# A change to a kernel

A Trainium2 kernel in raw Bass. Each change is traced through the code before it is run; then its result is given, and at the end why.

## The inputs

From the reference program:

~~~python
D_MODEL = 1024
BATCH = 1
SEQ = 128
DEPTH = 2
DEC_BATCH = 1
DEC_SEQ = 128
PAST_LEN = 128
GRID_W = 64
NORM_EPS = 1e-6
MLA_HEADS = 4
MLA_NOPE = 128
MLA_ROPE = 64
MLA_V = 128
Q_LORA = 384
KV_LORA = 256
ROPE_BASE = 10000.0
MLA_SCALE = (MLA_NOPE + MLA_ROPE) ** -0.5
Q_BLOCK = 128
GDN_HEADS = 4
GDN_DK = 64
GDN_DV = 64
GDN_CONV = 3
GDN_CHUNK = 64
RWKV_HEADS = 4
RWKV_N = 64
RWKV_W_LORA = 64
RWKV_A_LORA = 64
RWKV_G_LORA = 128
RWKV_GN_EPS = 64e-5
N_EXPERTS = 64
TOP_K = 8
N_GROUPS = 8
TOPK_GROUPS = 4
D_EXPERT = 256
D_SHARED = 256
ROUTE_SCALE = 2.5
MOE_BLOCK = 128
MLA_W = MLA_HEADS * MLA_V
GDN_QK = GDN_HEADS * GDN_DK
GDN_W = GDN_HEADS * GDN_DV
RWKV_W = RWKV_HEADS * RWKV_N
MIX_W = MLA_W + GDN_W + RWKV_W
GDN_CONV_CH = 2 * GDN_QK + GDN_W
P_MLA = Q_LORA + KV_LORA + MLA_ROPE
P_GDN = GDN_CONV_CH + GDN_W + 4 * GDN_HEADS
P_RWKV = 3 * RWKV_W + 2 * RWKV_W_LORA + 2 * RWKV_A_LORA + RWKV_G_LORA
P_IN = P_MLA + P_GDN + P_RWKV
~~~

The reference program's inputs, by name, type and shape:

~~~text
x_prompt: float32 [1, 128, 1024]
x_sample: float32 [1, 128, 1024]
cache_mla_ckv: float32 [1, 2, 128, 256]
cache_mla_kpe: float32 [1, 2, 128, 64]
state_gdn: float32 [1, 2, 2, 4, 64, 64]
state_rwkv: float32 [1, 2, 2, 4, 64, 64]
c: float32 [1, 1024]
c_ctx: float32 [1024]
ada_w: float32 [2, 1024, 6144]
ada_b: float32 [2, 6144]
norm1: float32 [2, 1024]
w_in: float32 [2, 1024, 2896]
mla_q_norm: float32 [2, 384]
mla_w_uq: float32 [2, 384, 768]
mla_kv_norm: float32 [2, 256]
mla_w_ukv: float32 [2, 256, 1024]
gdn_conv: float32 [2, 3, 768]
gdn_a_log: float32 [2, 2, 4]
gdn_dt_bias: float32 [2, 2, 4]
gdn_norm: float32 [2, 64]
rwkv_mu_prev: float32 [2, 1152]
rwkv_mu_next: float32 [2, 1152]
rwkv_w0: float32 [2, 2, 256]
rwkv_w2: float32 [2, 2, 64, 256]
rwkv_a0: float32 [2, 2, 256]
rwkv_a2: float32 [2, 2, 64, 256]
rwkv_g2: float32 [2, 128, 256]
rwkv_k_k: float32 [2, 256]
rwkv_k_a: float32 [2, 256]
rwkv_r_k: float32 [2, 4, 64]
rwkv_gn_w: float32 [2, 256]
rwkv_gn_b: float32 [2, 256]
w_out: float32 [2, 1024, 1024]
norm2: float32 [2, 1024]
moe_router: float32 [2, 1024, 64]
moe_bias: float32 [2, 64]
moe_w_gu: float32 [2, 64, 1024, 512]
moe_w_down: float32 [2, 64, 256, 1024]
shared_w_gu: float32 [2, 1024, 512]
shared_w_down: float32 [2, 256, 1024]
norm_f: float32 [1024]
~~~

## The kernel

This version passes the check below. Parts that the changes do not touch are left out, as marked.

~~~python
from contextlib import ExitStack
import numpy as np
import concourse.bass as bass
from concourse import mybir
F32 = mybir.dt.float32
I32 = mybir.dt.int32
BF16 = mybir.dt.bfloat16
F32R = mybir.dt.float32r
U32 = mybir.dt.uint32
ALU = mybir.AluOpType
ACT = mybir.ActivationFunctionType
AX = mybir.AxisListType.X
# ... lines 13 to 15 left out
LAYERS = 2
# ... lines 17 to 21 left out
GRID_W = 64
ROPE_BASE = 10000.0
N = 64
GN_EPS = 64e-5
P_MLA = QL + KVL + ROPE
Z_G = P_MLA
Z_GATE = Z_G + 3 * HEADS * N
Z_AB = Z_GATE + HEADS * N
Z_R = Z_AB + 4 * HEADS
Z_K, Z_V = Z_R + 256, Z_R + 512
Z_WD, Z_AD, Z_GD = Z_R + 768, Z_R + 896, Z_R + 1024
P_IN = Z_R + 1152
ZC = 6
ZW = [512] * 5 + [P_IN - 2560]
EXPERTS = 64
FF = 256
ROUTE_SCALE = 2.5
TOP_K = 8
BIG = 1e30
CAP = 64
PAIRS_MAIN = EXPERTS // 2
# ... lines 43 to 49 stand in the diff
TURNED = T + 2 * PARTS
LEVELS = 6
CONV = 384
SHIFTED = [Z_G + CONV * c for c in range(2)] + [Z_R + CONV * c for c in range(3)]
CONSTS = {}
CW = 0
for _n, _w in [("ident", 128), ("ones", 128), ("tri0", 128), ("tri1", 128), ("strict0", 128), ("strict1", 128),
               ("cen0", 128), ("cen1", 128), ("half0", 1), ("half1", 1),
               ("cos", 64), ("sin", 64), ("before", 64), ("iota", 2 * T + CAP), ("index", 64)] + \
              [(f"level{k}", 128) for k in range(LEVELS)] + [("eye", 64), ("far", 128)]:
    CONSTS[_n] = (CW, _w)
    CW += _w
def constants():
    p, f = np.arange(T)[:, None], np.arange(T)[None, :]
    c = {"ident": p == f, "ones": np.ones((T, T)), "tri0": p <= f, "tri1": p >= f, "strict0": p < f,
         "strict1": p > f, "cen0": (p <= f) * 1.0 - (p < T // 2), "cen1": (p >= f) * 1.0 - (p >= T // 2),
         "half0": p < T // 2, "half1": p >= T // 2}
    half = ROPE // 2
    inv = ROPE_BASE ** (-np.arange(0, half, 2) / half)
    ang = np.stack([(p // GRID_W) * inv[None], (p % GRID_W) * inv[None]], 1)
# ... lines 70 to 73 left out
    c["index"] = 1 + np.arange(EXPERTS)[None, :] + 0 * p
    c["before"] = np.broadcast_to((j < i).reshape(1, 64), (T, 64))
# ... lines 76 to 200 left out
def pieces(l):
# ... lines 202 to 207 left out
    return [(w, i % SLOTS) for i, w in enumerate(p)] + [(w, i % 2) for i, w in enumerate(spare)] + \
        [("router", 2), ("shared", 3)]
SLOTS = 4
# ... lines 211 to 217 left out
def parts_used(l, piece):
    la, j, q = piece[1:]
    before = [(a, b) for a in range(LAYERS) for b in range(3) if (a, b) < (la, j)]
    return sum(len(counted(*p)) for p in before) + counted(la, j).index(q) + 1
# ... lines 222 to 229 left out
def ring_before(l, s):
    return ring_pieces(l - 1, s) + 16 * (EXPERTS // SLOTS + PAIRS_MORE * (s < 2)) if l else 0
def ring_pieces(l, s):
    return ring_in_at(l, max(i for i, p in enumerate(PIECES[l]) if p[1] == s))
DOWN_LAYER = [16 * EXPERTS // SLOTS + 16 * PAIRS_MORE * (s < 2) + 16 * (s == 3) for s in range(SLOTS)]
def build(nc, a, consts, outs):
# ... lines 236 to 241 left out
    with ExitStack() as ctx:
        def sb(name, n, parts=128):
            return ctx.enter_context(nc.sbuf_tensor(name, [parts, n], F32))
        def sem(name):
            return ctx.enter_context(nc.semaphore(name))
        ring = [sb(f"ring{s}", 4096) for s in range(SLOTS)]
# ... lines 248 to 254 left out
        SP = sb("small_params", 3088)
        SM = sb("small", 2196)
        YR = ctx.enter_context(nc.sbuf_tensor("y_parts", [128, 2 * D], F32R))
        OHT = ctx.enter_context(nc.sbuf_tensor("onehot_turned", [128, 4 * T], F32R))
        most = ctx.enter_context(nc.sbuf_tensor("more_blocks", [128, 1 + 2 * MORE], I32))
# ... lines 260 to 377 left out
        down = [v3(W1[:, 2048 * s:2048 * s + 2048], 2) for s in range(SLOTS)]
# ... lines 379 to 388 left out
        for name, w in [("chosen", 128), ("pos", 128), ("cnt", 64), ("actT0", 256), ("actT1", 256),
                        ("oh0", 128), ("oh1", 128), ("parts", 64 * PARTS), ("part_f", 128), ("w_terms", 2 * PARTS), ("actT_0", 256), ("actT_1", 256),
                        ("first", 64), ("over", 64), ("scan", 64), ("slot", 64), ("hold", 64),
# ... lines 392 to 411 left out
        ring_in = [sem(f"ring_in{s}") for s in range(SLOTS)]
        down_in = [sem(f"down_in{s}") for s in range(SLOTS)]
# ... lines 414 to 466 left out
        rows_split = sem("rows_split")
        sh_full = sem("shared_gu_full")
        sh_silu = sem("shared_silu")
        sh_act = sem("shared_act")
        sh_turn = sem("shared_act_turned")
        sh_ready = sem("shared_actT_ready")
        sh_y = sem("shared_y_full")
        cnt_ready = sem("counts_ready")
        oh_ready = sem("onehot_ready")
        xT_full = sem("xT_full")
        xT = {"A": sem("xT_ready_a"), "V": sem("xT_ready_v")}
        g_full = sem("gu_full")
        silu_e = sem("pair_silu")
        act_done = sem("pair_act")
        t_full = sem("act_turned")
        t_ready = sem("turned_ready")
        y_full = sem("y_full")
        hi_ready = sem("y_hi_ready")
        lo_ready = sem("y_lo_ready")
        w_full = sem("slot_weights_full")
# ... lines 487 to 493 stand in the diff
        y_out = sem("y_out")
        narrow_turns = sem("narrow_turns")
        block = ctx.enter_context(nc.Block())
        @block.sync
        def _(sp):
            def chunk(ap):
                return ap.rearrange("a (k p) n -> p (a k) n", p=128)
            def pairs(ap):
                return ap.rearrange("a (p k) n -> p (a k) n", p=128)
            def blocks(ap):
                return ap.rearrange("a (h p k) n -> p (a h) k n", h=2, p=128)
            def whole(ap):
                return ap.rearrange("a (h p k) n -> p (a h) (k n)", h=2, p=128)
            c16 = v3(sm["c16"], 2)
            for g, src in enumerate((a["c_ctx"].rearrange("(a n) -> a n", a=1), a["c"])):
                sp.dma_start(c16[:, g, :], src.rearrange("a (p k) -> p (a k)", p=128)).then_inc(c_in, 16)
            for l in range(LAYERS):
                def piece(i, k, n, src):
                    held = held_by(l, i)
                    slot = PIECES[l][i][1]
# ... lines 514 to 535 left out
                for i, (what, _) in enumerate(PIECES[l]):
# ... lines 537 to 541 left out
                    if what[0] == "ada":
                        la, j, q = what[1:]
                        piece(i, 2, 2048, pairs(a["ada_w"][la:la + 1, :, 2048 * j:2048 * j + 2048])[:, 2 * q:2 * q + 2, :])
                        if l == 0 and i == SLOTS - 1:
# ... lines 546 to 556 left out
                    elif what == "router":
                        sp.wait_ge(mixed, l * 2 + 2)
                        piece(i, 2, 4 * EXPERTS, whole(a["moe_router"][l:l + 1, :, :]))
# ... lines 560 to 565 left out
                base = l * PAIRS_LAYER
# ... lines 567 to 570 left out
                def main_pair(p, u, first):
                    for i in range(2):
                        s = 2 * u + i
                        if first:
                            if s < 3:
                                sp.wait_ge(filled, tiles.filled(l, last_tile([w for w, t in PIECES[l] if t == s][-1])))
                            else:
                                sp.wait_ge(sh_full, l * 2 + 2)
                        elif i == 0:
                            sp.wait_ge(g_full, base + p - 1)
                        sp.nop().then_inc(own_step, 1)
                        load_gu(s, l * EXPERTS + 2 * p + i)
                    for i in range(2):
                        s = 2 * u + i
                        if first and s == 3:
                            sp.wait_ge(sh_y, l + 1)
                        elif not first and i == 0:
                            sp.wait_ge(y_full, base + p - 1)
                        sp.nop().then_inc(own_step, 1)
                        load_down(s, l * EXPERTS + 2 * p + i)
                for u in range(2):
                    main_pair(u, u, True)
# ... lines 593 to 595 left out
                with sp.Fori(1, PAIRS_MAIN // 2) as it:
                    for u in range(2):
                        main_pair(2 * it + u, u, False)
                sp.wait_ge(most_ready, l + 1)
                sp.nop().then_inc(own_step, 1)
                more_here = sp.value_load(most[0:1, 0:1], min_val=0, max_val=MORE)
                def more_pair(j, first=False):
                    e = [sp.value_load(most[0:1, bass.ds(2 * j + (1 + s), 1)], min_val=0, max_val=EXPERTS - 1)
                         for s in range(2)]
                    sp.wait_ge(g_full if first else y_full, base + j + (PAIRS_MAIN - first))
                    sp.nop().then_inc(own_step, 1)
                    for s in range(2):
                        load_gu(s, l * EXPERTS + e[s])
                    if first:
                        sp.wait_ge(y_full, base + (PAIRS_MAIN - 1))
                        sp.nop().then_inc(own_step, 1)
                    for s in range(2):
                        load_down(s, l * EXPERTS + e[s])
                def no_more(j, n):
                    sp.wait_ge(y_full, base + j + PAIRS_MAIN)
                    sp.nop().then_inc(own_step, 1)
# ... lines 617 to 634 stand in the diff
                sp.wait_ge(y_ready, g + 1)
                sp.dma_start(dst[0], xo[:, g, :]).then_inc(y_out, 16)
            sp.wait_ge(y_out, 32)
            sp.wait_ge(ckv_out, 32 * LAYERS)
            sp.wait_ge(state_out, 32 * LAYERS)
        @block.tensor
        def _(pe):
            def tile(l, name):
                settled[0] = False
                i = tiles.index[l][name]
                assert i == order[0], name
                order[0] += 1
                if i >= 8:
                    need(l, tiles.order[l][i - 8])
                return P[:, i % 8, :]
            def need(l, name):
                pe.wait_ge(empty[tiles.who[l][name]], tiles.emptied(l, name))
            def turn_narrow(out, src, unit):
                if not settled[0]:
                    pe.nop().then_inc(narrow_turns, 1)
# ... lines 655 to 660 left out
            for l in range(LAYERS):
# ... lines 662 to 1166 left out
                w = v3(piece("router")[:, 0:KD * EXPERTS], KD)
                for g in range(2):
                    b = tile(l, ("route", g))
                    need(l, ("h2", g, 1))
                    for k in range(KD):
                        last = mm(b[:, 0:EXPERTS], hT[:, k, 128 * g:128 * g + 128], w[:, k, :], k == 0, k == KD - 1)
# ... lines 1173 to 1198 left out
                pe.wait_ge(down_in[3], l * DOWN_LAYER[3] + 16)
# ... lines 1200 to 1214 left out
                base = l * PAIRS_LAYER
                turned_oh = v3(P[:, tb, 512 - 2 * TURNED:512], 2)
                def gather(i, n, free=None):
                    pe.wait_ge(oh_ready, n + 1)
                    if free is not None:
                        pe.wait_ge(lo_ready, 2 * free)
                    pe.nop().then_inc(narrow_turns, 1)
                    for k in range(KD):
                        for q, part in enumerate((rows_hi, rows_mid, rows_lo)):
                            for g in range(2):
                                last = pe.matmul(P[:, xy[k // 4], 128 * (k % 4):128 * (k % 4) + 128],
                                                 part[:, g, 128 * k:128 * k + 128], oh[i][:, g, :],
                                                 start=q == 0 and g == 0, stop=q == 2 and g == 1,
                                                 skip_group_check=True)
                    last.then_inc(xT_full, 1)
                def gate_up(i, n, s0, loaded, free=None):
                    for s in range(2):
                        pe.wait_ge(ring_in[s0 + s], loaded[s])
                    for eng in "AV":
                        pe.wait_ge(xT[eng], n + 1)
                    if free is not None:
                        pe.wait_ge(act_done, free)
                    pe.nop().then_inc(narrow_turns, 1)
                    for k in range(KD):
                        for s in range(2):
                            last = pe.matmul(P[64 * s:64 * s + 64, gb, :], xe[i][:, k, 64 * s:64 * s + 64],
                                             v3(ring[s0 + s][:, :], KD)[:, k, :], start=k == 0, stop=k == KD - 1,
                                             skip_group_check=True)
                    last.then_inc(g_full, 1)
                def turn(i, n, free=None):
                    pe.wait_ge(act_done, n + 1)
                    if free is not None:
                        pe.wait_ge(t_ready, free)
                    pe.nop().then_inc(narrow_turns, 1)
                    pe.wait_ge(w_ready, n + 1)
                    for f in range(2):
                        last = pe.transpose(P[:, tb, 128 * f:128 * f + 128], act_[i][:, 128 * f:128 * f + 128], ident)
                    last.then_inc(t_full, 1)
                def turn_onehot(i, n, free=None):
                    pe.wait_ge(oh_ready, n + 1)
                    if free is not None:
                        pe.wait_ge(t_ready, free)
                    pe.nop().then_inc(narrow_turns, 1)
                    for g in range(2):
                        last = mm(turned_oh[:, g, :], oh[i][:, g, :], identw[:, i, g, 0:TURNED], True, True)
                    last.then_inc(w_full, 1)
                def down_proj(i, n, s0, loaded, free=None):
                    for s in range(2):
                        pe.wait_ge(down_in[s0 + s], loaded[s])
                    pe.wait_ge(t_ready, n + 1)
                    if free is not None:
                        for eng in "AV":
                            pe.wait_ge(xT[eng], free)
                    pe.nop().then_inc(narrow_turns, 1)
                    for h in range(2):
                        for f in range(2):
                            for s in range(2):
                                last = pe.matmul(P[64 * s:64 * s + 64, xy[h], :], aeT[i][:, f, 64 * s:64 * s + 64],
# ... lines 1273 to 1301 stand in the diff
                    pe.wait_ge(identb_ready, 1)
                turn_onehot(0, base)
                for u in range(2):
                    main_pair(u, u, 0, first=True)
# ... lines 1306 to 1342 stand in the diff
                return ap[l:l + 1, :].partition_broadcast(128)
            def f(l, name):
                act.wait_ge(filled, tiles.filled(l, name))
                return P[:, tiles.bank(l, name), :]
            def done(ins, name):
                assert tiles.rank[now[0]][name] == cnt[0] + 1 and tiles.who[now[0]][name] == "A", name
                cnt[0] += 1
                ins.then_inc(empty["A"], 1)
            cnt, now = [0], [0]
            c16 = v3(sm["c16"], 2)
            act.dma_start(C[:, 0:128], consts[:, 0:128]).then_inc(ident_in, 16)
            for g, src in enumerate((a["x_prompt"], a["x_sample"])):
                act.dma_start(x[:, g, :], src[0]).then_inc(x_in, 16)
            act.dma_start(bias_rows[0:24, :], a["ada_b"].rearrange("l (m n) -> (l m) n", n=512)).then_inc(adab_in, 16)
            for w, name in enumerate(("norm1", "norm2")):
                act.dma_start(bias_rows[24 + 4 * w:28 + 4 * w, :], a[name].rearrange("l (h n) -> (l h) n", n=512)
                              ).then_inc(adab_in, 16)
            act.wait_ge(zeroed, 1)
            act.activation(sm["rs"][:, 0:1], sm["cT"][:, 4:5], ACT.Silu)
            act.wait_ge(c_in, 32)
# ... lines 1363 to 1366 left out
            for l in range(LAYERS):
# ... lines 1368 to 1625 left out
                def root(first, last, at):
                    act.wait_ge(fin_v, l * 6 + at)
                    nq = sm["nqk"].rearrange("p (g n) -> p g n", g=2)[:, first:last, 0:4]
                    act.activation(nq, nq, ACT.Sqrt).then_inc(fin_a, last - first)
# ... lines 1630 to 1681 left out
                for g in range(2):
                    name = ("route", g)
                    done(act.activation(sm["scores"][:, 64 * g:64 * g + 64], f(l, name)[:, 0:EXPERTS], ACT.Sigmoid), name)
# ... lines 1685 to 1700 left out
                base = l * PAIRS_LAYER
                xy, gb = sh_banks[4:6], tiles.bank(l, ("pos",))
                def x_half(i, n):
                    act.wait_ge(xT_full, n + 1)
                    act.activation(xe[i][:, 0:4, :], v3(P[:, xy[0], :], 4), ACT.Copy).then_inc(xT["A"], 1)
                def silu(i, n):
                    act.wait_ge(g_full, n + 1)
                    act.activation(sg[i], P[:, gb, 0:FF], ACT.Silu).then_inc(silu_e, 1)
                def turned(i, n):
                    act.wait_ge(t_full, n + 1)
                    act.activation(aeT[i], v3(P[:, tb, 0:256], 2), ACT.Copy).then_inc(t_ready, 1)
                turned_oh = v3(P[:, tb, 512 - 2 * TURNED:512], 2)
                def weights(i, n):
                    act.wait_ge(w_full, n + 1)
                    act.activation(ohT[i], turned_oh[:, :, 0:T], ACT.Copy)
                    for s in range(2):
                        half, cols = slice(CAP * s, CAP * s + CAP), slice(T + PARTS * s, T + PARTS * s + PARTS)
                        last = act.activation(v3(moe["w_terms"], 2)[half, :, :], turned_oh[half, :, cols], ACT.Copy,
                                              accum_out=slot_w[half, i:i + 1])
                    act.drain()
                    act.nop().then_inc(w_ready, 1)
                def y_parts(n):
# ... lines 1723 to 1747 stand in the diff
                    weights(0, n)
                    silu(0, n)
                    turned(0, n)
                    y_parts(n)
                def no_more(n):
                    act.drain()
# ... lines 1754 to 1771 stand in the diff
                act.activation(PR[:, 0:D], x[:, g, :], ACT.Square, accum_out=sm["ss"][:, g:g + 1])
                act.drain()
                act.activation(sm["rs"][:, g:g + 1], sm["ss"][:, g:g + 1], ACT.Sqrt, bias=sm["eps"], scale=1.0 / D
                               ).then_inc(rs_ready, 1)
        @block.vector
        def _(dve):
            def f(l, name):
                dve.wait_ge(filled, tiles.filled(l, name))
                return P[:, tiles.bank(l, name), :]
            def done(ins, name):
                assert tiles.rank[now[0]][name] == cnt[0] + 1 and tiles.who[now[0]][name] == "V", name
                cnt[0] += 1
                ins.then_inc(empty["V"], 1)
            def done_both(ins, names):
                for name in names:
                    assert tiles.rank[now[0]][name] == cnt[0] + 1 and tiles.who[now[0]][name] == "V", name
                    cnt[0] += 1
                ins.then_inc(empty["V"], 2)
            def tt(out, p, q, op):
                return dve.tensor_tensor(out, p, q, op)
# ... lines 1792 to 1802 left out
            for l in range(LAYERS):
# ... lines 1804 to 1821 left out
                def take_ada(la, j):
                    name = ("modT", la, j)
                    b = f(l, name)
                    groups = b.rearrange("p (k m h c) -> p m h k c", k=4, m=2, h=2)[:, :, :, :, 0:2]
                    for m in range(2):
                        last = tt(modT[:, la, 2 * j + m, :, :].rearrange("p (h k) g -> p h k g", h=2), groups[:, m, :, :, :],
# ... lines 1828 to 1886 left out
                for blk, g in ((0, 0), (1, None), (2, 1)):
                    if g is None:
# ... lines 1889 to 2187 left out
                def take_pairs(name, g, first, second):
                    for d in range(2):
# ... lines 2190 to 2192 left out
                        for s, (dst, mask) in enumerate(((first, f"strict{d}"), (second, f"tri{d}"))):
# ... lines 2194 to 2278 left out
                for g in range(2):
# ... lines 2280 to 2294 left out
                    tt(w64, w64, cst("before"), ALU.mult)
# ... lines 2296 to 2345 left out
                base = l * PAIRS_LAYER
                sums, xy, gb = sh_banks[0:4], sh_banks[4:6], tiles.bank(l, ("pos",))
                def two(ap):
                    return ap.rearrange("p g (e c) -> p g e c", c=CAP)
                def spread(ap):
                    return ap.rearrange("p g (e a) -> p g e a", a=1).to_broadcast([128, 2, ap.shape[2], CAP])
                def select(i, e):
                    ramp = cst("iota")[:, 0:CAP].rearrange("p (a b c) -> p a b c", a=1, b=1).to_broadcast([128, 2, 2, CAP])
                    tt(two(oh[i]), ramp, spread(pos[:, :, bass.ds(e, 2)]), ALU.is_equal)
                    dve.tensor_copy(identw[:, i, :, T:T + 2 * PARTS], comb_parts[:, :, bass.ds(PARTS * e, 2 * PARTS)])
                    dve.drain()
                    dve.nop().then_inc(oh_ready, 1)
                def x_half(i, n):
                    dve.wait_ge(xT_full, n + 1)
                    dve.tensor_copy(xe[i][:, 4:8, :], v3(P[:, xy[1], :], 4)).then_inc(xT["V"], 1)
                def gated(i, n):
                    dve.wait_ge(w_ready, n + 1)
                    dve.wait_ge(silu_e, n + 1)
                    dve.scalar_tensor_tensor(out=by_chunk(act_[i]), in0=by_chunk_in(P[:, gb, FF:2 * FF]),
                                             scalar=slot_w[:, i:i + 1], in1=by_chunk_in(sg[i]), op0=ALU.mult,
                                             op1=ALU.mult).then_inc(act_done, 1)
                def y_parts(n):
# ... lines 2368 to 2382 stand in the diff
                x_half(0, base)
# ... lines 2384 to 2397 stand in the diff
                        at = dve.value_load(most[0:1, bass.ds(2 * j + (1 + MORE + s), 1)], min_val=0, max_val=NOWHERE)
                        half = slice(CAP * s, CAP * s + CAP)
                        ramp = many(cst("iota")[:, bass.ds(at, CAP)], 2)
                        tt(oh[0][:, :, half], ramp, pos[:, :, bass.ds(e, 1)].to_broadcast([128, 2, CAP]),
                           ALU.is_equal)
                        dve.tensor_copy(identw[:, 0, :, T + PARTS * s:T + PARTS * s + PARTS],
# ... lines 2404 to 2409 stand in the diff
                def no_more(n):
                    dve.drain()
# ... lines 2412 to 2432 stand in the diff
                    dve.drain()
                    tt(x[:, g, :], x[:, g, :], xs[:, g, :], ALU.add)
                    dve.drain()
                    dve.nop().then_inc(x_done, 1)
            dve.wait_ge(normf_in, 16)
            for g in range(2):
                norm(2 * LAYERS, g)
                dve.scalar_tensor_tensor(out=xo[:, g, :], in0=x[:, g, :], scalar=sm["rs"][:, 2 + g:3 + g], in1=normf,
                                         op0=ALU.mult, op1=ALU.mult).then_inc(y_ready, 1)
        @block.gpsimd
        def _(pool):
            pool.memset(sm["eps"], EPS)
            pool.memset(sm["cT"], 0.0).then_inc(zeroed, 1)
            pool.wait_ge(const_in, 16)
            pool.wait_ge(ident_in, 16)
            pool.tensor_copy(identw[:, :, :, 0:T].rearrange("p i g n -> p (i g) n"), many(ident, 4)).then_inc(identb_ready, 1)
            pool.tensor_copy(farb, cst("far"))
            for d in range(2):
                last = pool.tensor_copy(strictb[:, d, :], cst(f"strict{d}"))
            last.then_inc(masks_ready, 1)
            for l in range(LAYERS):
# ... lines 2454 to 2470 left out
                row = {n: moe[n][0:1, :] for n in ("cnt", "first", "over", "scan", "slot", "hold", "hit", "eid", "off",
                                                   "sum")}
                pool.wait_ge(cnt_ready, l + 1)
                pool.nop().then_inc(own_step, 1)
# ... lines 2475 to 2481 left out
                pool.tensor_copy(row["first"], row["over"])
                pool.drain()
                src, dst = row["first"], row["scan"]
                for k in range(6):
                    step = 1 << k
                    pool.tensor_tensor(dst[:, step:], src[:, step:], src[:, 0:EXPERTS - step], ALU.add)
# ... lines 2488 to 2490 left out
                pool.tensor_copy(most[0:1, 0:1], src[:, EXPERTS - 1:EXPERTS])
# ... lines 2492 to 2495 left out
                for c in (1, 2, 3):
# ... lines 2497 to 2501 left out
                    for half in range(2):
                        js = slice(MORE // 2 * half, MORE // 2 * half + MORE // 2)
                        hit = v3(row["hit"], MORE // 2)
                        pool.tensor_tensor(hit, many(row["slot"], MORE // 2),
                                           wide(cst("iota", 1)[:, 1 + js.start:1 + js.stop], EXPERTS), ALU.subtract)
# ... lines 2507 to 2511 left out
                        n = EXPERTS // 2
# ... lines 2513 to 2558 left out
~~~

## The check

Each version is built for the chip and then run in the instruction-level simulator with its race detector on. The run must end, and the outputs must be finite and agree with the reference within bounds. A version can fail by a data race, a semaphore race, a deadlock, NaN or inf, wrong values, a read of memory that it has not written, or a refusal by the build. The simulator fills memory that was never written with NaN and refuses most reads of bytes that still belong to an earlier tile. The race detector takes semaphore waits and drains, with what follows from them, as order. Queue order serves between TensorE's matmuls and transposes, except in the row-tile case below; on another engine it does not order a compute instruction's write after an earlier compute instruction's read, whatever the distance. It also counts as data races, when nothing orders them, two engines on one PSUM bank and 32-partition quadrant, reads included; two matmuls from different row tiles of one tiling mode into one bank and quadrant; and two Pool instructions in which different Q7 cores both read or both write the same 16 partitions, the cores being counted from each operand's start partition. A wait on an engine's compute instruction covers its earlier compute instructions. Most reads of SBUF or PSUM bytes last written under another tensor's name are refused, padding included.

## Change 1, to the kernel above

~~~diff
--- before.py
+++ after.py
@@ -43,7 +43,7 @@
 MORE = TOP_K * 2 * T // CAP
 PAIRS_MORE = MORE // 2
 PAIRS_LAYER = PAIRS_MAIN + PAIRS_MORE
-MORE_STEPS = [(0, 1), (1, 4), (4, PAIRS_MORE)]
+MORE_STEPS = [(1, 4), (4, PAIRS_MORE)]
 NOWHERE = 2 * T
 PARTS = 3
 IDENTW = T + 2 * PARTS + 2
@@ -487,7 +487,7 @@
         w_ready = sem("slot_weights_ready")
         identb_ready = sem("identity_bf16_ready")
         masks_ready = sem("masks_bf16_ready")
-        summed = sem("pairs_summed")
+        summed = [sem(f"pairs_summed{g}") for g in range(2)]
         own_step = sem("own_step")
         normf_in = sem("normf_in")
         y_ready = sem("y_ready")
@@ -617,18 +617,23 @@
                     for s in range(2):
                         sp.nop().then_inc(ring_in[s], 16 * n)
                         sp.nop().then_inc(down_in[s], 16 * n)
-                for j0, j1 in MORE_STEPS:
+                def more_steps(steps):
+                    j0, j1 = steps[0]
                     with sp.If(2 * j0 < more_here):
-                        if j1 == j0 + 1:
-                            more_pair(j0, first=True)
-                        else:
-                            with sp.Fori(j0, j1) as j:
-                                with sp.If(2 * j < more_here):
-                                    more_pair(j)
-                                with sp.Else():
-                                    no_more(j, 1)
+                        with sp.Fori(j0, j1) as j:
+                            with sp.If(2 * j < more_here):
+                                more_pair(j)
+                            with sp.Else():
+                                no_more(j, 1)
+                        if steps[1:]:
+                            more_steps(steps[1:])
                     with sp.Else():
-                        no_more(j0, j1 - j0)
+                        no_more(j0, PAIRS_MORE - j0)
+                with sp.If(0 < more_here):
+                    more_pair(0, first=True)
+                    more_steps(MORE_STEPS)
+                with sp.Else():
+                    no_more(0, PAIRS_MORE)
                 sp.wait_ge(y_full, base + PAIRS_LAYER)
                 sp.nop().then_inc(own_step, 1)
             for g, dst in enumerate((y_prompt, y_sample)):
@@ -1273,29 +1278,36 @@
                                                  down[s0 + s][:, f, 512 * h:512 * h + 512], start=f == 0, stop=f == 1,
                                                  skip_group_check=True)
                     last.then_inc(y_full, 1)
-                def combine(i, n):
+                def no_more(n):
+                    for sm_ in (y_full, g_full, xT_full, w_full, t_full):
+                        pe.nop().then_inc(sm_, n)
+                def combine(i, n, groups=(0, 1), last_of=False, none_left=0):
                     pe.wait_ge(lo_ready, 2 * n + 2)
                     pe.wait_ge(w_ready, n + 1)
                     pe.nop().then_inc(narrow_turns, 1)
-                    for g in range(2):
+                    for g in groups:
                         for h in range(2):
                             for part in (y_hi, y_lo):
                                 last = pe.matmul(P[:, sums[2 * g + h], :], ohT[i][:, g, :], part[:, h, :], start=False,
                                                  stop=True, skip_group_check=True)
-                    return last
-                def main_pair(p, u, it, first=False, final=False):
+                        if last_of:
+                            last.then_inc(summed[g], 1)
+                        if none_left and g == 0:
+                            no_more(none_left)
+                def main_pair(p, u, it, first=False):
                     n = base + p
                     s0 = 2 * u
                     gate_up(u, n, s0, [ring_pieces(l, s) + 16 * (it + 1) for s in (s0, s0 + 1)], None if first and u == 0 else n)
-                    if not (final and u == 1):
-                        gather(1 - u, n + 1, None if first and u == 0 else n)
+                    gather(1 - u, n + 1, None if first and u == 0 else n)
                     turn(u, n, None if first and u == 0 else n)
                     if not (first and u == 0):
                         combine(1 - u, n - 1)
-                    if not (final and u == 1):
-                        turn_onehot(1 - u, n + 1, n + 1)
-                    down_proj(u, n, s0, [l * DOWN_LAYER[s] + 16 * (it + 1) + 16 * (s == 3) for s in (s0, s0 + 1)],
-                              None if final and u == 1 else n + 2)
+                    turn_onehot(1 - u, n + 1, n + 1)
+                    down_proj(u, n, s0, [l * DOWN_LAYER[s] + 16 * (it + 1) + 16 * (s == 3) for s in (s0, s0 + 1)], n + 2)
+                def end_turn(u, n):
+                    combine(1 - u, n - 1, (0,))
+                    turn(u, n, n)
+                    combine(1 - u, n - 1, (1,))
                 pe.wait_ge(rows_split, l * 2 + 2)
                 gather(0, base)
                 if l == 0:
@@ -1306,37 +1318,66 @@
                 with pe.Fori(1, PAIRS_MAIN // 2 - 1) as it:
                     for u in range(2):
                         main_pair(2 * it + u, u, it)
-                for u in range(2):
-                    main_pair(PAIRS_MAIN - 2 + u, u, PAIRS_MAIN // 2 - 1, final=True)
-                combine(1, base + (PAIRS_MAIN - 1)).then_inc(summed, 1)
+                main_pair(PAIRS_MAIN - 2, 0, PAIRS_MAIN // 2 - 1)
                 pe.wait_ge(most_ready, l + 1)
                 pe.nop().then_inc(own_step, 1)
                 more_here = pe.value_load(most[0:1, 0:1], min_val=0, max_val=MORE)
+                end = base + (PAIRS_MAIN - 1)
+                main_gu = [ring_pieces(l, s) + 16 * (PAIRS_MAIN // 2) for s in range(SLOTS)]
+                main_down = [l * DOWN_LAYER[s] + 16 * (PAIRS_MAIN // 2) + 16 * (s == 3) for s in range(4)]
+                gate_up(1, end, 2, main_gu[2:4], end)
+                def more_gu(j):
+                    return [main_gu[s] + 16 * (j + 1) for s in range(2)]
+                def more_down(j):
+                    return [main_down[s] + 16 * (j + 1) for s in range(2)]
                 def more_pair(j):
                     n = base + j + PAIRS_MAIN
                     gather(0, n, n)
                     turn_onehot(0, n, n)
-                    gate_up(0, n, 0, [ring_pieces(l, s) + 16 * (j + 1) + 16 * EXPERTS // SLOTS
-                                      for s in range(2)], n)
+                    gate_up(0, n, 0, more_gu(j), n)
                     turn(0, n, n)
-                    down_proj(0, n, 0, [l * DOWN_LAYER[s] + 16 * (j + 1) + 16 * EXPERTS // SLOTS
-                                        for s in range(2)])
-                    combine(0, n).then_inc(summed, 1)
-                def no_more(n):
-                    for sm_ in (xT_full, w_full, g_full, t_full, y_full, summed):
-                        pe.nop().then_inc(sm_, n)
-                for j0, j1 in MORE_STEPS:
+                    down_proj(0, n, 0, more_down(j))
+                    combine(0, n, last_of=True)
+                def none_summed(n):
+                    for g in range(2):
+                        pe.nop().then_inc(summed[g], n)
+                def more_steps(steps, started=None):
+                    j0, j1 = steps[0]
                     with pe.If(2 * j0 < more_here):
-                        if j1 == j0 + 1:
-                            more_pair(j0)
+                        if started is not None:
+                            combine(0, started, last_of=True)
+                        with pe.Fori(j0, j1) as j:
+                            with pe.If(2 * j < more_here):
+                                more_pair(j)
+                            with pe.Else():
+                                no_more(1)
+                                none_summed(1)
+                        if steps[1:]:
+                            more_steps(steps[1:])
+                    with pe.Else():
+                        none_summed(PAIRS_MORE - j0)
+                        if started is not None:
+                            combine(0, started, last_of=True, none_left=PAIRS_MORE - j0)
                         else:
-                            with pe.Fori(j0, j1) as j:
-                                with pe.If(2 * j < more_here):
-                                    more_pair(j)
-                                with pe.Else():
-                                    no_more(1)
-                    with pe.Else():
-                        no_more(j1 - j0)
+                            no_more(PAIRS_MORE - j0)
+                with pe.If(0 < more_here):
+                    n = end + 1
+                    gather(0, n, end)
+                    turn(1, end, end)
+                    combine(0, end - 1)
+                    turn_onehot(0, n, n)
+                    down_proj(1, end, 2, main_down[2:4], n + 1)
+                    gate_up(0, n, 0, more_gu(0), n)
+                    combine(1, end, (0,), last_of=True)
+                    turn(0, n, n)
+                    combine(1, end, (1,), last_of=True)
+                    down_proj(0, n, 0, more_down(0))
+                    more_steps(MORE_STEPS, end + 1)
+                with pe.Else():
+                    end_turn(1, end)
+                    down_proj(1, end, 2, main_down[2:4])
+                    none_summed(PAIRS_MORE)
+                    combine(1, end, last_of=True, none_left=PAIRS_MORE)
         @block.scalar
         def _(act):
             def row(ap, l):
@@ -1723,25 +1764,23 @@
                     act.wait_ge(y_full, n + 1)
                     for h in range(2):
                         act.activation(y_hi[:, h, :], P[:, xy[h], :], ACT.Copy).then_inc(hi_ready, 1)
-                def main_pair(p, u, final=False):
+                def main_pair(p, u):
                     n = base + p
                     silu(u, n)
-                    if not (final and u == 1):
-                        x_half(1 - u, n + 1)
+                    x_half(1 - u, n + 1)
                     turned(u, n)
-                    if not (final and u == 1):
-                        weights(1 - u, n + 1)
+                    weights(1 - u, n + 1)
                     y_parts(n)
                 x_half(0, base)
                 weights(0, base)
                 with act.Fori(0, PAIRS_MAIN // 2 - 1) as it:
                     for u in range(2):
                         main_pair(2 * it + u, u)
-                for u in range(2):
-                    main_pair(PAIRS_MAIN - 2 + u, u, final=True)
+                main_pair(PAIRS_MAIN - 2, 0)
                 act.wait_ge(most_ready, l + 1)
                 act.nop().then_inc(own_step, 1)
                 more_here = act.value_load(most[0:1, 0:1], min_val=0, max_val=MORE)
+                end = base + (PAIRS_MAIN - 1)
                 def more_pair(j):
                     n = base + j + PAIRS_MAIN
                     x_half(0, n)
@@ -1754,18 +1793,29 @@
                     for sm_ in (xT["A"], w_ready, silu_e, t_ready):
                         act.nop().then_inc(sm_, n)
                     act.nop().then_inc(hi_ready, 2 * n)
-                for j0, j1 in MORE_STEPS:
+                def more_steps(steps):
+                    j0, j1 = steps[0]
                     with act.If(2 * j0 < more_here):
-                        if j1 == j0 + 1:
-                            more_pair(j0)
-                        else:
-                            with act.Fori(j0, j1) as j:
-                                with act.If(2 * j < more_here):
-                                    more_pair(j)
-                                with act.Else():
-                                    no_more(1)
+                        with act.Fori(j0, j1) as j:
+                            with act.If(2 * j < more_here):
+                                more_pair(j)
+                            with act.Else():
+                                no_more(1)
+                        if steps[1:]:
+                            more_steps(steps[1:])
                     with act.Else():
-                        no_more(j1 - j0)
+                        no_more(PAIRS_MORE - j0)
+                with act.If(0 < more_here):
+                    main_pair(PAIRS_MAIN - 1, 1)
+                    silu(0, end + 1)
+                    turned(0, end + 1)
+                    y_parts(end + 1)
+                    more_steps(MORE_STEPS)
+                with act.Else():
+                    silu(1, end)
+                    turned(1, end)
+                    y_parts(end)
+                    no_more(PAIRS_MORE)
             root_table()
             for g in range(2):
                 act.wait_ge(x_done, 2 * LAYERS + (g + 1))
@@ -2368,15 +2418,13 @@
                     for h in range(2):
                         dve.wait_ge(hi_ready, 2 * n + (h + 1))
                         tt(y_lo[:, h, :], P[:, xy[h], :], y_hi[:, h, :], ALU.subtract).then_inc(lo_ready, 1)
-                def main_pair(p, u, final=False):
+                def main_pair(p, u):
                     n = base + p
                     gated(u, n)
-                    if not (final and u == 1):
-                        x_half(1 - u, n + 1)
-                    if not final:
-                        dve.wait_ge(t_full, n + 1)
-                        dve.nop().then_inc(own_step, 1)
-                        select(u, 2 * p + 4)
+                    x_half(1 - u, n + 1)
+                    dve.wait_ge(t_full, n + 1)
+                    dve.nop().then_inc(own_step, 1)
+                    select(u, 2 * p + 4)
                     y_parts(n)
                 select(0, 0)
                 select(1, 2)
@@ -2384,14 +2432,13 @@
                 with dve.Fori(0, PAIRS_MAIN // 2 - 1) as it:
                     for u in range(2):
                         main_pair(2 * it + u, u)
-                for u in range(2):
-                    main_pair(PAIRS_MAIN - 2 + u, u, final=True)
+                end = base + (PAIRS_MAIN - 1)
+                gated(0, end - 1)
+                x_half(1, end)
                 dve.wait_ge(most_ready, l + 1)
                 dve.nop().then_inc(own_step, 1)
                 more_here = dve.value_load(most[0:1, 0:1], min_val=0, max_val=MORE)
-                def more_pair(j):
-                    n = base + j + PAIRS_MAIN
-                    dve.wait_ge(t_full, n)
+                def select_more(j):
                     dve.nop().then_inc(own_step, 1)
                     for s in range(2):
                         e = dve.value_load(most[0:1, bass.ds(2 * j + (1 + s), 1)], min_val=0, max_val=EXPERTS - 1)
@@ -2404,6 +2451,10 @@
                                         comb_parts[:, :, bass.ds(PARTS * e, PARTS)])
                     dve.drain()
                     dve.nop().then_inc(oh_ready, 1)
+                def more_pair(j):
+                    n = base + j + PAIRS_MAIN
+                    dve.wait_ge(t_full, n)
+                    select_more(j)
                     x_half(0, n)
                     gated(0, n)
                     y_parts(n)
@@ -2412,21 +2463,36 @@
                     for sm_ in (oh_ready, xT["V"], act_done):
                         dve.nop().then_inc(sm_, n)
                     dve.nop().then_inc(lo_ready, 2 * n)
-                for j0, j1 in MORE_STEPS:
+                def more_steps(steps):
+                    j0, j1 = steps[0]
                     with dve.If(2 * j0 < more_here):
-                        if j1 == j0 + 1:
-                            more_pair(j0)
-                        else:
-                            with dve.Fori(j0, j1) as j:
-                                with dve.If(2 * j < more_here):
-                                    more_pair(j)
-                                with dve.Else():
-                                    no_more(1)
+                        with dve.Fori(j0, j1) as j:
+                            with dve.If(2 * j < more_here):
+                                more_pair(j)
+                            with dve.Else():
+                                no_more(1)
+                        if steps[1:]:
+                            more_steps(steps[1:])
                     with dve.Else():
-                        no_more(j1 - j0)
-                dve.wait_ge(summed, (l + 1) * (1 + PAIRS_MORE))
-                dve.nop().then_inc(own_step, 1)
-                for g in range(2):
+                        no_more(PAIRS_MORE - j0)
+                with dve.If(0 < more_here):
+                    dve.wait_ge(t_full, end)
+                    select_more(0)
+                    y_parts(end - 1)
+                    gated(1, end)
+                    x_half(0, end + 1)
+                    y_parts(end)
+                    gated(0, end + 1)
+                    y_parts(end + 1)
+                    more_steps(MORE_STEPS)
+                with dve.Else():
+                    y_parts(end - 1)
+                    gated(1, end)
+                    y_parts(end)
+                    no_more(PAIRS_MORE)
+                for g in range(2):
+                    dve.wait_ge(summed[g], (l + 1) * (1 + PAIRS_MORE))
+                    dve.nop().then_inc(own_step, 1)
                     for h in range(2):
                         cols = slice(512 * h, 512 * h + 512)
                         tt(xs[:, g, cols], P[:, sums[2 * g + h], :], gateB[:, g, cols], ALU.mult)
~~~

### Trace

**Step 1. Hunks in diff order.**
- `MORE_STEPS` loses `(0, 1)`.
- `summed` becomes two semaphores.
- SP: the ladder over extra pairs is nested, and skips are merged into `no_more(j0, PAIRS_MORE - j0)`.
- PE: `combine` gains `groups`, `last_of` and `none_left`. `final` goes. Pair 31 is unrolled and overlapped with extra pair 0. Banks `xy`, `gb`, `tb`, `sums`; buffers `oh`, `ohT`, `xe`, `act_`, `aeT`, `y_hi`, `y_lo`.
- ACT and DVE: matching reorder. `select_more` is split out and DVE waits `summed[g]` per group.

**Step 2. Constants.** MORE = 8·2·128/64 = 32, PAIRS_MORE = 16, PAIRS_LAYER = 48. `end` = base+31. The ladder is pair 0 alone, then j = 1..3, then j = 4..15.

**Step 3. Does each `summed[g]` gain 17 per layer?**
- No extras: `none_summed(16)` plus `combine(1, end, last_of=True)` gives 17.
- One extra pair: combine(end) 1, `none_summed(15)`, combine(started) 1, giving 17.
- Four or more steps: 1+1+3+12 = 17, whether the last twelve come from the loop or from `none_summed(12)`.

The nop increments may land before matmul increments in flight, but the sole wait, `(l + 1) * (1 + PAIRS_MORE)`, needs every one of them. The counts close it.

**Step 4. Ring thresholds.** `main_gu[s]` = ring_pieces+256, equal to the old `16 * (it + 1)` at it = 15. `more_gu(0)` = ring_pieces+272, equal to the old expression, since 16·EXPERTS//SLOTS = 256. `main_down[3]` keeps its extra 16. SP's first extra load waits `g_full` at base+31 (gate_up of pair 30 done) and `y_full` at base+31 (down_proj of pair 30 done), so slots 0 and 1 are free. Pair 31 uses slots 2 and 3.

**Step 5. The tail with extras: can it stall?** Let n = end+1.
- PE: gate_up(31), gather(n) waiting `oh_ready` n+1 and `lo_ready` 2·end, turn(31), combine(end-1), turn_onehot(n), down_proj(31) waiting `xT` n+1, gate_up(n), combine(end) group 0, turn(n), combine(end) group 1, down_proj(n).
- DVE: gated(end-1), x_half(end), select_more(0), y_parts(end-1), gated(end), x_half(n), y_parts(end), gated(n), y_parts(n).
- ACT: silu(end), x_half(n), turned(end), weights(n), y_parts(end), silu(n), turned(n), y_parts(n).

`oh_ready`: 2 + 30 selects = base+32, and select_more makes it base+33 = n+1. gather's `lo_ready` comes from y_parts(end-1), which needs only down_proj(30). That matmul needs `xT` end+1, given by x_half(end), ahead of DVE's branch. turn(31) needs gated(end), after y_parts(end-1). down_proj(31) needs both x_halves of n, fed by the gather. combine(end) needs y_parts(end), fed by down_proj(31). turn(n) needs gated(n), whose silu follows gate_up(n). Every wait points backward; no cycle.

**Step 6. PSUM reuse in that tail.**
- `xy`: gather(n) comes after y(end-1) is evacuated. down_proj(31) comes after x(n) is taken. down_proj(n) has no `free`, but gate_up(n) waited `xT` n+1 and combine(end) waited `lo_ready` 2·end+2.
- `gb`: gate_up(n) waits `act_done` ≥ end+1.
- `tb`: one-hot columns start at 512-268 = 244 and overlap the turned columns 0..255. turn_onehot(n) waits `t_ready` ≥ end+1, and turn(n) waits `w_ready` ≥ n+1. Both overlaps are closed.

**Step 7. SBUF reuse.** Is `y_hi` overwritten while combine reads it? ACT's y_parts(m) waits only `y_full` m+1, so combine(m-1) must precede down_proj(m) on PE. It does for m = 31 and for m = n. In `more_steps`, `combine(0, started...)` precedes every later down_proj. The Trainium skill's TensorE page says matmuls start and complete in program order, so the wait covers the earlier reads.
- `oh[0]` and `identw` slot 0: select_more(0) follows `dve.wait_ge(t_full, end)`, behind gather and turn_onehot of pair 30.
- `ohT[0]`: weights(n) waits on turn_onehot(n), after combine(0, end-1).
- `slot_w[:,0]`: turn_onehot(n) waits `t_ready` ≥ end+1, which follows gated(end), hence gated(end-1).
- `sg[0]`: through gate_up(n)'s `act_done`. `act_[0]`: through `t_full`. `aeT[0]`: turn(n) follows down_proj(30).

**Step 8. Tail without extras.** PE: combine(end-1) group 0, turn(31), combine(end-1) group 1, down_proj(31), combine(end). DVE runs y_parts(end-1) before gated(end), matching the first combine. down_proj has no `free`: pair 31's x was taken before down_proj(30), and y(end-1) was evacuated before combine. Fine.

**Step 9. Early nops.** `no_more(none_left)` is issued after group 0's matmuls while group 1 is pending. The Trainium skill's PSUM page warns that a nop increment is no completion signal. The earlier increments of `y_full`, `g_full`, `xT_full`, `w_full` and `t_full` have all landed, because combine's `lo_ready` wait follows them. The printed waiter on the raised `y_full` is SP, which then refills rings; combine reads only `ohT`, `y_hi` and `y_lo`. ACT and DVE skips follow a drain and raise counts only after the last needed evacuation. SP's `no_more(1, 15)` waits `y_full` base+33, reached by down_proj(n), and `no_more(4, 12)` waits base+36. Both are reachable.

**Step 10. Loop trips.** j = 1: PE combines `started`, gathers with `lo_ready` 2n, and `t_ready` ≥ n holds. j = 2 skipped: `no_more(1)` comes after combine(j = 1) waited for evacuation. j = 15 ends at base+48 on every count that rises by one per pair.

**Step 11. Final read.** DVE reads `sums[0]` and `sums[1]` after `summed[0]` while PE may write `sums[2]` and `sums[3]`: different banks, so no collision. `summed[1]` guards the rest. `x_done` for group 0 can now come before group 1's combine ends. Next-layer ACT code that could write `YR` or `OHT` is left out; those are tensors of their own, and PE's next work queues behind combine.

**Step 12. Build matters.** `16 * n` on a nop reaches 256, where 192 was the largest before; the Trainium skill does not state a limit. One semaphore is added; the total is not visible. Nested If/Else inside If already occurred, though with a Fori between.

**Step 13. Weighing.** No printed line leaves a hazard. The riskiest new access is `select_more(0)` overwriting `oh[0]` early, closed by `dve.wait_ge(t_full, end)`. Next is ACT's `y_hi` overwrite, closed by PE's order of combine before down_proj. Remaining doubt lies in the 256 increment and in unseen next-layer writes. The forecast is a pass.

Verdict before the run: it passes the check (chance of passing: 82 in 100).

### Result

The version passed the check.

## Why change 1 passed

A near version failed with a semaphore race:

~~~text
SemaphoreRace: PE (I-4450) increments semaphore 186:y_full from 33 to 48 and is not ordered after SP (I-455)'s wait for it >= 33, which can be met by PE (I-4138) (incremented it to 33) and also by this update: on hardware the wait may pass after either.
~~~

From that version to this one (the hunks that bear on the fault; 2 others are left out):

~~~diff
--- before.py
+++ after.py
@@ -1334,15 +1339,12 @@
                     down_proj(0, n, 0, more_down(j))
                     combine(0, n, last_of=True)
-                def no_more(n):
-                    for sm_ in (y_full, g_full, xT_full, w_full, t_full):
-                        pe.nop().then_inc(sm_, n)
                 def none_summed(n):
                     for g in range(2):
                         pe.nop().then_inc(summed[g], n)
-                def more_steps(steps, before=None):
+                def more_steps(steps, started=None):
                     j0, j1 = steps[0]
                     with pe.If(2 * j0 < more_here):
-                        if before:
-                            before()
+                        if started is not None:
+                            combine(0, started, last_of=True)
                         with pe.Fori(j0, j1) as j:
                             with pe.If(2 * j < more_here):
@@ -1354,8 +1356,9 @@
                             more_steps(steps[1:])
                     with pe.Else():
-                        no_more(PAIRS_MORE - j0)
                         none_summed(PAIRS_MORE - j0)
-                        if before:
-                            before()
+                        if started is not None:
+                            combine(0, started, last_of=True, none_left=PAIRS_MORE - j0)
+                        else:
+                            no_more(PAIRS_MORE - j0)
                 with pe.If(0 < more_here):
                     n = end + 1
@@ -1370,11 +1373,10 @@
                     combine(1, end, (1,), last_of=True)
                     down_proj(0, n, 0, more_down(0))
-                    more_steps(MORE_STEPS, lambda: combine(0, end + 1, last_of=True))
+                    more_steps(MORE_STEPS, end + 1)
                 with pe.Else():
                     end_turn(1, end)
                     down_proj(1, end, 2, main_down[2:4])
-                    no_more(PAIRS_MORE)
                     none_summed(PAIRS_MORE)
-                    combine(1, end, last_of=True)
+                    combine(1, end, last_of=True, none_left=PAIRS_MORE)
         @block.scalar
         def _(act):
~~~

The easiest place to break is the early skip credit. In layer 0 with one or two extra blocks, `down_proj(0, n, 0, more_down(0))` raises `y_full` from 32 to 33, and PE then skips 15 pairs by raising it to 48. SP's `no_more(0 + 1, 15)`, that is `no_more(j0, PAIRS_MORE - j0)`, waits for 33.

The near version issued `no_more(PAIRS_MORE - j0)` before the deferred combine. Nothing held that nop until the matmul had completed, and the skill's PSUM page says a nop's increment can fire while a matmul is in flight. Either update could meet SP's wait, as the message says: I-4138 to 33, I-4450 from 33 to 48.

Here `no_more(none_left)` sits inside `combine`, behind `pe.wait_ge(lo_ready, 2 * n + 2)`. That count comes from DVE's subtractions, which wait on `hi_ready`, which ACT raises after `act.wait_ge(y_full, n + 1)`. The increment to 33 has therefore landed before the nop, and it alone meets SP's wait. The branch without extras has the same shape: 32, then 48, behind the same wait.

The message states the failing rule. That ordering after the first increment is enough, without ordering after SP's wait itself, is inferred from the pass. Placement after group 0's matmuls is likely not needed for this.

On a chip. No chip run of this version is shown, and a pass in the simulator leaves that open.

The trace in hindsight. Step 9 decided it. It said the earlier increments "have all landed, because combine's `lo_ready` wait follows them", which is the chain that separates this version from the near one, and it placed SP's wait at base+33. It did not name the two updates meeting one wait as the fault to avoid. Recounted: 2 + 30 + 1 selects give base+33, `summed[g]` gains 17 per layer on each path, and the nop increment grows from 192 to 256. The result settles, for the build, the doubts of step 12 over the 256 increment and the added semaphore, and, for the simulator on the paths that it ran, that of step 11 over next-layer writes. Steps 11 and 12 rested partly on left-out lines.

To carry over. When skip credits are issued by nops on a semaphore that matmuls also raise, and another engine waits for a value short of the credited total, check that the issuing engine has first drained, or waited on something that follows the last real increment or the wait for it, so that a waiter for that value cannot be met by the credit.
